# A change to a kernel

A Trainium2 kernel in Tile. Each change is traced through the code before it is run; then its result is given, and at the end why.

## The inputs

From the reference program:

~~~python
D_MODEL = 2048
BATCH = 1
SEQ = 256
DEPTH = 1
N_META = 16
POOL_WIDTH = D_MODEL // 2
POOL_WINDOWS = (2, 4, 8, 16)
N_POOL_GROUPS = len(POOL_WINDOWS)
POOL_GROUP_DIM = POOL_WIDTH // N_POOL_GROUPS
CONV_WIDTH = D_MODEL // 2
CONV_KERNEL = 31
D_FF = 4 * D_MODEL
IN_COLS = POOL_WIDTH + 2 * CONV_WIDTH + 2 * D_MODEL
RMS_EPS = 1e-6
LN_EPS = 1e-5
kernel_name = "hybrid_pool_conformer_gated_block"
_drawn_inputs = setup_inputs
def setup_inputs(seed: int = 0) -> dict:
    key = jax.random.key(seed)
    ks = jax.random.split(key, 24)
    f32 = jnp.float32
    n = lambda k, shape, s: jax.random.normal(k, shape, f32) * s
    gain = lambda k, shape: 1.0 + 0.05 * jax.random.normal(k, shape, f32)
    return {
        "x": jax.random.normal(ks[0], (BATCH, SEQ, D_MODEL), f32),
        "meta": n(ks[1], (N_META, D_MODEL), 1.0),
        "g_pre_mix": gain(ks[2], (DEPTH, D_MODEL)),
        "w_in": n(ks[3], (DEPTH, D_MODEL, IN_COLS), D_MODEL ** -0.5),
        "w_pool_grp": n(ks[4], (DEPTH, N_POOL_GROUPS, POOL_GROUP_DIM, POOL_GROUP_DIM), POOL_GROUP_DIM ** -0.5),
        "pool_scale": gain(ks[5], (DEPTH, POOL_WIDTH)),
        "w_pool_out": n(ks[6], (DEPTH, POOL_WIDTH, D_MODEL), POOL_WIDTH ** -0.5),
        "w_dw": n(ks[7], (DEPTH, CONV_KERNEL, CONV_WIDTH), CONV_KERNEL ** -0.5),
        "b_dw": n(ks[8], (DEPTH, CONV_WIDTH), 0.02),
        "conv_ln_g": gain(ks[9], (DEPTH, CONV_WIDTH)),
        "conv_ln_b": n(ks[10], (DEPTH, CONV_WIDTH), 0.02),
        "w_conv_out": n(ks[11], (DEPTH, CONV_WIDTH, D_MODEL), CONV_WIDTH ** -0.5),
        "w_o": n(ks[12], (DEPTH, D_MODEL, D_MODEL), D_MODEL ** -0.5),
        "g_post_mix": gain(ks[13], (DEPTH, D_MODEL)),
        "g_pre_mlp": gain(ks[14], (DEPTH, D_MODEL)),
        "w_up": n(ks[15], (DEPTH, D_MODEL, D_FF), D_MODEL ** -0.5),
        "w_down": n(ks[16], (DEPTH, D_FF, D_MODEL), D_FF ** -0.5),
        "g_post_mlp": gain(ks[17], (DEPTH, D_MODEL)),
    }
def setup_inputs(seed=0):
    import zlib
    import numpy as np
    out = dict(_drawn_inputs(seed))
    spreads = {}
    factors = {'b_dw': 3.682, 'conv_ln_b': 6.905}
    for name, (base, spread) in spreads.items():
        noise = np.random.default_rng([zlib.crc32(name.encode()), seed]).standard_normal(out[name].shape)
        drawn = base * np.exp(spread * noise) if base else spread * noise
        out[name] = __import__('jax').numpy.asarray(drawn.astype(out[name].dtype))
    for name, factor in factors.items():
        out[name] = (out[name] * factor).astype(out[name].dtype)
    return out
~~~

## The kernel

This version passes the check below. Parts that the changes do not touch are left out, as marked.

~~~python
from contextlib import ExitStack
import concourse.bass as bass
import concourse.tile as tile
from concourse import mybir
from concourse.masks import make_identity
from concourse._compat import with_exitstack
F32 = mybir.dt.float32
F32R = mybir.dt.float32r
I32 = mybir.dt.int32
AF = mybir.ActivationFunctionType
ALU = mybir.AluOpType
PSUM = bass.MemoryType.PSUM
P = 128
CK = 4
CW = 512
RMS_EPS = 1e-6
LN_EPS = 1e-5
class Plan:
# ... lines 19 to 25 left out
    def add(self, engine, cost, f, reads=(), writes=(), late=0.0):
        i = len(self.work)
        before = set()
        for b in reads:
            if b in self.writer:
                before.add(self.writer[b])
        for b in writes:
            before.update(self.readers.get(b, ()))
            if b in self.writer:
                before.add(self.writer[b])
        for b in reads:
            self.readers.setdefault(b, []).append(i)
        for b in writes:
            self.writer[b] = i
            self.readers[b] = []
        before.discard(i)
        self.work.append((engine, cost, f, sorted(before), late))
    def order(self):
        n = len(self.work)
        after = [[] for _ in range(n)]
        for i, (_, _, _, before, _) in enumerate(self.work):
# ... lines 47 to 49 left out
        for i, (engine, cost, _, _, _) in enumerate(self.work):
# ... lines 51 to 53 left out
        for i in reversed(range(n)):
            _, cost, _, _, late = self.work[i]
# ... lines 56 to 66 left out
        for _ in range(n):
# ... lines 68 to 76 left out
            e, cost, _, _, late = self.work[best]
# ... lines 78 to 96 left out
def hybrid_block(ctx: ExitStack, tc: tile.TileContext, ins: dict, out: bass.AP):
# ... lines 98 to 100 left out
    T, D = x.shape
    M = meta.shape[0]
    L = M + T
    NT = T // P
# ... lines 105 to 108 left out
    NG, GD, _ = w_grp.shape
# ... lines 110 to 119 left out
    FF = w_up.shape[1]
    PAD = TAPS - 1 - M
    assert PAD >= 0 and KP == KC == 8
    const = ctx.enter_context(tc.tile_pool(name="const", bufs=1))
    big = ctx.enter_context(tc.tile_pool(name="big", bufs=1))
    raws = ctx.enter_context(tc.tile_pool(name="raws", bufs=3))
    parts = ctx.enter_context(tc.tile_pool(name="parts", bufs=1))
    tmp = ctx.enter_context(tc.tile_pool(name="tmp", bufs=2))
# ... lines 128 to 134 left out
    def misc_tile(name):
        return psB.tile([P, CW], F32, tag="misc", name=name)
# ... lines 137 to 186 left out
    PF = 2 * CW
    NP = FF // PF
# ... lines 189 to 192 left out
    at = {"n": 0, "parts": 0}
# ... lines 194 to 200 left out
    def part_tile(tag, n, standing=False):
        key = f"{tag}{n % 3}"
        room = ready.pop(key) if key in ready else part_room(key, f"{tag}_{n}")
# ... lines 204 to 206 left out
    def open_chunk(loads=None):
        n = at["n"]
        at["n"] += 1
        src, (rows, width) = stream[n]
        raw = raws.tile([P, CK * CW], F32, tag="raw", name=f"raw_{n}")
        hi, lo = (part_tile(tag, at["parts"], n in standing_chunks) for tag in ("hi", "lo"))
        at["parts"] += 1
        flat, (raw, hi, lo) = raw, (t.rearrange("p (k c) -> p k c", k=rows) for t in (raw, hi, lo))
# ... lines 215 to 252 left out
    rb = const.tile([P, L], F32, name="rb")
# ... lines 254 to 313 left out
    for sign, base in ((1, 0), (-1, KD - 1)):
# ... lines 315 to 320 left out
        for _ in range(n):
# ... lines 322 to 357 left out
        src = x_in[:, t, sl]
        nc.scalar.activation(src, src, AF.Square, accum_out=ssq[:, t, b:b + 1])
# ... lines 360 to 366 left out
    def scale_roots():
# ... lines 368 to 374 left out
        sc["diag"] = [tmp.tile([P, L], F32R, tag="v", bufs=5, name=f"diag_{p}")
# ... lines 376 to 378 left out
        for t, at_, n in places:
            nc.vector.tensor_scalar_mul(hi[:, at_:at_ + n], ident[:, :n], r[:, t:t + 1])
        for t, at_, n in places:
# ... lines 382 to 384 left out
    def sum_rows(dst, parts):
        for n, part in enumerate(parts):
            nc.tensor.matmul(dst, ones, part, start=n == 0, stop=n == len(parts) - 1)
# ... lines 388 to 396 left out
    def mm2_high(acc, hi, act, k, cs, start, ts=slice(0, T), stop=False):
# ... lines 398 to 401 left out
    def mm2_low(acc, lo, act, k, cs, stop=False):
# ... lines 403 to 406 left out
        mm2_high(acc, hi, act, k, cs, first, stop=last)
        mm2_low(acc, lo, act, k, cs, stop=last)
# ... lines 409 to 430 left out
    def split(dst, k, src):
# ... lines 432 to 523 left out
    for _ in range(3):
# ... lines 525 to 551 left out
    GK = GD // P
# ... lines 553 to 568 left out
    def pool_items(g):
        w = 1 << g
        src = level(g - 1)[:, GK:, :] if g else z
        dst = level(g)
# ... lines 573 to 575 left out
        def add(q):
            at_ = first_col(g + q // GK) + lo_
            def f():
                nc.vector.tensor_add(dst[:, q:q + GK, at_:], src[:, q:q + GK, at_:],
                                     src[:, q:q + GK, at_ - w:L - w])
            return f
# ... lines 582 to 608 left out
        parts = []
# ... lines 610 to 668 left out
    after = []
# ... lines 670 to 742 left out
        dst = m[:, n * CK:(n + 1) * CK, :, t * P:(t + 1) * P]
# ... lines 744 to 775 left out
    later = {}
    class Norm:
# ... lines 778 to 785 left out
        def steps(self, t, last=None):
# ... lines 787 to 803 left out
    def square_of(src, norm, t, n, scale=1.0):
        junk = tmp.tile([P, CW], F32, tag="junk", bufs=1, name=f"sq_{norm}_{n}_{t}")
        nc.scalar.activation(junk, src, AF.Square, scale=scale, accum_out=norm[:, t, n:n + 1])
# ... lines 807 to 814 left out
    plan = Plan()
# ... lines 816 to 820 left out
    FORM_OF = {"3": SA4, "5": SA1, "6": SA2, "7": SA3}
    COLS_OF = {"P": 0, "R": 2}
    INTO = {"4": (1, 0), "2": (0, 0), "3": (0, 1), "5": (1, 1)}
    GIVES_O = {"1": [(0, 0, 1)], "6": [(0, 1, -1)], "7": [(1, 0, 1), (1, 1, -1)],
               "5": [(0, 1, 1)]}
    STEPS = "P2 X02 P1 P5 P3 P6 X03 R1 P7 X22 P4 X12 R3 R5 X13 R6 H R2 R7 X23 R4 X32 X33"
# ... lines 827 to 829 left out
    room_of[2] = raws.tile([P, CK * CW], F32, tag="raw", name="raw_o2")
# ... lines 831 to 836 left out
    steps = STEPS.split()
# ... lines 838 to 863 left out
    def loads_o():
        while wanted and free_rooms:
# ... lines 866 to 874 left out
            room = room_at[key] = free_rooms.pop(0)
# ... lines 876 to 881 left out
        src = source_o((0, COLS_OF[g] + 1))
# ... lines 883 to 890 left out
    def split_room(i, room, rows=CK, up=False):
        box, n, q = boxes.setdefault(i, {}), first_p + i, (first_p + i) % 3
        raw = room_of[room][:, :CK * CW]
# ... lines 894 to 903 left out
    def place_h1():
        later["h1"] = big.tile([P, NT, D], F32, tag="k8", bufs=2, name="h1")
# ... lines 906 to 908 left out
        plan.add("DVE", 2.22, lambda: nc.vector.tensor_add(a_, a_, b_),
                 reads=(f"raw{to}", f"raw{room}"), writes=(f"raw{to}",))
    def weights_o(i):
        s = steps[i]
        room = room_at[raw_key(s)]
# ... lines 914 to 930 left out
    def forms_o(f):
        dst, src, name = Sf[:, f[0], f[1]], A[:, f[0], f[1]], f"S{f[0]}{f[1]}"
        plan.add("ACT", 0.53, lambda: nc.scalar.copy(dst[:, :, 0, :], src), reads=("A",),
                 writes=(name,))
        plan.add("DVE", 0.62, lambda: nc.vector.tensor_sub(dst[:, :, 1, :], src,
                                                           f32(dst[:, :, 0, :])),
                 reads=("A", name), writes=(name,))
    def multiply(acc, box, form, start, stop, ks=range(CK)):
        for k in ks:
            for n, (a_, w_) in enumerate(((0, "hi"), (0, "lo"), (1, "hi"))):
# ... lines 941 to 944 left out
    begun = set()
    given = [0]
    gives = []
    def product_o(i):
        s = steps[i]
        q = (first_p + i) % 3
        parts_ = [f"hi{q}", f"lo{q}"]
        def add(bank, form, names, start, stop):
            begun.add(bank)
            plan.add("PE", 2.72, lambda: multiply(banks_o[bank], boxes[i], form, start, stop),
                     reads=parts_ + names, writes=(bank,))
        if s[0] == "X":
            n, kb = int(s[1]), int(s[2])
            for t in range(1 if i >= len(steps) - 2 else NT):
                bank = f"c{t}{n}"
                add(bank, m_block(t, kb), [f"m{kb}{t}"], bank not in begun, kb == 3)
            return
        g, n = s
        bank = "ab"["PR".index(g)] if n in "167" else "c%d%d" % (INTO[n][0], COLS_OF[g] + INTO[n][1])
        if n in A_OF:
            form, names = m_block(*A_OF[n]), []
        else:
            at_ = FORM_OF[n]
            form, names = (lambda k, a_: Sf[:, at_[0], at_[1], k, a_, :]), [f"S{at_[0]}{at_[1]}"]
        add(bank, form, names, n == "1" or bank not in begun, True)
        if n in GIVES_O:
# ... lines 971 to 973 left out
            assert all(j != j_ for j_, _, _ in gives)
            plan.add("ACT", 0.5, lambda: nc.scalar.copy(st, banks_o[bank]), reads=(bank,),
                     writes=(f"st{j}",))
        for t, c, sign in GIVES_O.get(n, ()):
            def f(name=f"c{t}{COLS_OF[g] + c}", add_=(nc.vector.tensor_add if sign > 0 else
                                                      nc.vector.tensor_sub)):
                add_(banks_o[name], banks_o[name], st)
            gives.append((j, f"c{t}{COLS_OF[g] + c}", lambda f=f, j=j, name=f"c{t}{COLS_OF[g] + c}":
                          plan.add("DVE", 0.62, f, reads=(f"st{j}",), writes=(name,))))
    def new_banks(make, *names):
        for name in names:
            def f(name=name):
                banks_o[name] = make(f"o_{name}")
            plan.add("PE", 0.0, f, writes=(name,) + (("mt0", "mt1") if make is misc_tile else ()))
    def m_last(t):
        f_pe, f_hi, f_lo = feature_steps(NB - 1, t, mt_of(NB - 1, t))
        plan.add("PE", 0.45, f_pe, writes=(f"mt{t}",))
        plan.add("ACT", 0.53, f_hi, reads=(f"mt{t}",), writes=(f"m3{t}",))
        plan.add("DVE", 0.62, f_lo, reads=(f"mt{t}", f"m3{t}"), writes=(f"m3{t}",))
    def load_g_mix():
        later["g_mix"] = g = big.tile([P, D], F32, tag="a", name="g_mix")
        nc.gpsimd.dma_start(g, ins["g_post_mix"].broadcast_to([P, D]))
    def evac_o(n, t, bank):
        plan.add("ACT", 0.65, lambda: square_of(banks_o[bank], norm1.ssq, t, n), reads=(bank,),
                 writes=("junk", f"ssq{t}"))
        plan.add("DVE", 0.62, lambda: last_factor(og[:, t, block(n)], banks_o[bank], n),
                 reads=(bank, "g_mix"), writes=(f"og{t}{n}",))
    new_banks(acc_tile, *(f"c{t}{n}" for n in range(NB - 1) for t in range(NT)))
    plan.add("DVE", 2.2, lambda: None, writes=[f"S{t}{h}" for t in range(2) for h in range(2)]
# ... lines 1003 to 1010 left out
    for i, s in enumerate(steps):
        for n in ((COLS_OF[s[0]], COLS_OF[s[0]] + 1) if s[0] in COLS_OF else (int(s[1]),)):
            last_step[n] = i
    for i, s in enumerate(steps):
        for w in range(max(i, 2), min(i + 3, len(steps))):
            if w not in boxes:
                weights_o(w)
        if s == "P1":
            new_banks(misc_tile, "a", "b")
        if s in ("R3", "R5", "X32", "X33") and "c03" not in made:
            made.append("c03")
            for t in range(NT):
                plan.add("PE", 0.0, lambda t=t: banks_o.update({f"c{t}3": acc_tile(f"o_c{t}3")}),
                         writes=(f"c{t}3", f"c{t}0"))
        product_o(i)
        for entry in list(gives):
            if entry[1] in begun:
                gives.remove(entry)
# ... lines 1029 to 1036 left out
        if i == max(last_step[n] for n in range(NB - 1)):
            for t in range(NT):
                plan.add("DVE", 0.4, lambda t=t: norm1.start(t), reads=(f"ssq{t}",),
                         writes=(f"v{t}",))
    assert not gives
    split_room(len(steps), room_at["U", 0], CK, True)
    at["parts"] = first_p + len(steps) + 1
    at["n"] += 3
    early = {}
    def split_early(n, tag, gone):
        raw = room_of[room_at["U", n]][:, :CK * CW]
        def high():
            early[n] = both = big.tile([P, 2, CK * CW], F32R, tag=tag, name=f"parts_up{n}")
            nc.scalar.copy(both[:, 0, :], raw)
        def low():
            nc.vector.tensor_sub(early[n][:, 1, :], raw, f32(early[n][:, 0, :]))
        name = f"raw{room_at['U', n]}"
# ... lines 1054 to 1056 left out
        plan.add("DVE", 2.22, low, reads=(name, f"early{n}"), writes=(f"early{n}",))
# ... lines 1058 to 1060 left out
    h1 = later["h1"]
    last_o = [banks_o["c03"], banks_o["c13"]]
    two = [boxes[len(steps) - 2], boxes[len(steps) - 1]]
    ups = [(boxes[len(steps)]["hi"], boxes[len(steps)]["lo"])]
# ... lines 1065 to 1067 left out
    def u2_tiles(t0, n, k0, nk):
        pt = misc_tile(f"ht_{t0}_{k0}").rearrange("p (k c) -> p k c", k=nk)
# ... lines 1070 to 1096 left out
    multiply(last_o[1], two[0], m_block(1, 2), False, False)
    multiply(last_o[1], two[1], m_block(1, 3), False, False, (0, 1))
    both(u2_tiles(0, 1, 0, CK))
    multiply(last_o[1], two[1], m_block(1, 3), False, True, (2, 3))
    square_of(last_o[1], norm1.ssq, 1, NB - 1)
    high, low = u2_tiles(0, 1, CK, CK)
    chain = norm1.steps(1)
# ... lines 1104 to 1106 left out
    for i, f in enumerate(chain[1:]):
# ... lines 1108 to 1113 left out
    def up_high(kc, t):
        for k in range(CK):
            for j, acc in enumerate(accs):
# ... lines 1117 to 1119 left out
    def up_low(kc):
        for k in range(CK):
            for j, acc in enumerate(accs):
# ... lines 1123 to 1152 left out
    A1, A2, S3, S1 = range(4)
    S2, S4 = 2, 3
    KH = PF // (2 * P)
    forms = []
    for b in range(2):
# ... lines 1158 to 1164 stand in the diff
    S2Q = S3Q
    def q_room(f):
        if f == S4Q and "s4" not in later:
            later["s4"] = tmp.tile([P, CW], F32, tag="junk", bufs=1, name="s4_q")
        return (later["s4"] if f == S4Q else F_raw[:, f, :]).rearrange("p (k t) -> p k t", k=KH)
    room_of = {}
    for b, tag in enumerate("ac"):
        room_of[b] = big.tile([P, CK * CW], F32, tag=tag, name=f"raw_{tag}")
# ... lines 1173 to 1205 stand in the diff
    def source(what, i):
        if what[0] == "U":
            h, pr, c = int(what[1]), "ab".index(what[2]), int(what[3])
            return columns(w_up, c * HALF[0], HALF[0], i * PF + h * CW + pr * HALF_CW, HALF)[0]
# ... lines 1210 to 1233 stand in the diff
            last_use[r] = n
    free_rooms = list(room_of)
    room_at = {}
    def load(r):
        src, (rows, width) = source(*r)
        room = room_at[r] = free_rooms.pop(0)
        ahead = len(room_at) <= 2
        plan.add("SP", 0.0 if ahead else 3.1, lambda: nc.sync.dma_start(
            room_of[room].rearrange("p (k c) -> p k c", k=rows), src),
            writes=(f"raw{room}",), late=len(room_at) if ahead else 3.6)
    def loads():
        while to_load and free_rooms:
            load(to_load.pop(0))
    split_at = {}
    first_n = at["parts"] - len(opened)
    slots = [(first_n + m_) % 3 for m_ in range(len(opened))]
    for m_, (hi_, lo_, _, _) in enumerate(opened):
        split_at[m_] = {"hi": hi_, "lo": lo_}
    FOURTH = 3
    wide_from = 1 + products.index("P5")
    oldest = [first_n % 3, (first_n + 1) % 3, (first_n + 2) % 3]
    oldest = oldest[len(opened):] + oldest[:len(opened)]
    before = {}
    for m_ in range(len(opened), len(products)):
        if m_ == wide_from:
            oldest.insert(0, FOURTH)
        slot = next(q for q in oldest if q != FOURTH or products[m_][0] != "U")
        oldest.remove(slot)
        oldest.append(slot)
        before[m_] = max((e for e, q in enumerate(slots) if q == slot), default=-1)
        slots.append(slot)
    def part_of(tag, m_, standing):
        if slots[m_] != FOURTH:
            return part_tile(tag, slots[m_], standing)
        if "pair" not in later:
            later["pair"] = big.tile([P, 2, CK * CW], F32R, tag="k8", bufs=2, name="fourth_pair")
        return later["pair"][:, HALVES.index(tag), :]
    def split_raw(m_, room, names):
        box = split_at[m_] = {}
        q = slots[m_]
        up = products[m_][0] == "U"
        rows = HALF[0] if up else CK
        raw = room_of[room].rearrange("p (k c) -> p k c", k=rows)
        def high():
            box["hi"] = part_of("hi", m_, up).rearrange("p (k c) -> p k c", k=rows)
            nc.scalar.copy(box["hi"], raw)
        def low():
            box["lo"] = part_of("lo", m_, up).rearrange("p (k c) -> p k c", k=rows)
            nc.vector.tensor_sub(box["lo"], raw, f32(box["hi"]))
        plan.add("ACT", 1.83, high, reads=names, writes=(f"hi{q}",))
        plan.add("DVE", 2.22, low, reads=names + [f"hi{q}"], writes=(f"lo{q}",))
# ... lines 1285 to 1291 stand in the diff
                plan.add("DVE", 2.22, lambda a_=room_of[rooms[0]][:, :CK * CW],
                         b_=room_of[rooms[1]][:, :CK * CW]: nc.vector.tensor_add(a_, a_, b_),
                         reads=names, writes=names[:1])
            elif what[:5] == "bring":
                src, (rows, _) = source(what[6:], raws_[0][1])
# ... lines 1297 to 1299 left out
            else:
                split_raw(at_, rooms[0], names)
            for r in raws_:
                if last_use[r] == done:
                    free_rooms.append(room_at[r])
            loads()
    last_use_order = list(uses)
# ... lines 1307 to 1309 left out
    box2 = {}
    def square_h1(t, n):
        return lambda: square_of(h1[:, t, block(n)], ssq2, t, n)
    def mean2():
        box2["v"] = v = tmp.tile([P, NT], F32, tag="tot", name="tot2")
        nc.vector.reduce_sum(v, ssq2, axis=mybir.AxisListType.X)
        nc.vector.tensor_scalar(v, v, 1.0 / D, RMS_EPS, op0=ALU.mult, op1=ALU.add)
    def root2():
        box2["q"] = tmp.tile([P, NT], F32, tag="rs", bufs=1, name="rs_q_2")
        nc.scalar.activation(box2["q"], box2["v"], AF.Sqrt)
    def diag2():
        rsqrt(r2, box2["q"], box2["v"])
        bits, p_bits = (x_.bitcast(I32) for x_ in (r2, p2))
        nc.vector.tensor_scalar(p_bits, bits, EXPONENT, None, op0=ALU.bitwise_and)
        box2["diag"] = tmp.tile([P, T], F32R, tag="junk", bufs=1, name="diag2")
        for t in range(NT):
            nc.vector.tensor_scalar_mul(box2["diag"][:, t * P:(t + 1) * P], ident, p2[:, t:t + 1])
    def eps_of_scaled():
        nc.vector.tensor_scalar(eps2.bitcast(I32), r2.bitcast(I32), MANTISSA, ONE,
                                op0=ALU.bitwise_and, op1=ALU.bitwise_or)
        for _ in range(2):
            nc.vector.tensor_mul(eps2, eps2, eps2)
# ... lines 1332 to 1338 stand in the diff
            both_, f32(both_), rb[:, None, :T].broadcast_to([P, 2 * CK, T])),
            reads=("rb",), writes=(f"u2{g // 2}",))
    def up_pair(h, pr, i, accs, acc_names, s_name, s_tile):
        box = {}
        def half(j):
            def f():
                box[j] = tmp.tile([P, T], F32, tag="v", bufs=5, name=f"half_{h}{pr}{j}_{i}")
                nc.scalar.copy(box[j], accs[j][:, :T])
            return f
        def total(j):
            def f():
                if j == 0:
                    box["s"] = s_tile().rearrange("p (j t) -> p j t", j=2)
                nc.vector.tensor_add(box["s"][:, j, :], box[j], accs[j][:, T:])
            return f
        for j in range(2):
            plan.add("ACT", 0.28, half(j), reads=(acc_names[j],), writes=(f"t{j}",))
            plan.add("DVE", 0.35, total(j), reads=(acc_names[j], f"t{j}"), writes=(s_name,))
        rest = (h, pr, i, s_name, box)
        if "rb" in plan.writer:
            relu_squared(*rest)
        else:
            unscaled.append(rest)
    unscaled = []
    def relu_squared(h, pr, i, s_name, box):
        ks = slice(2 * pr, 2 * pr + 2)
        def relu_times():
            s = box["s"]
            nc.vector.scalar_tensor_tensor(s, s, 0.0, rb[:, None, :T].broadcast_to([P, 2, T]),
# ... lines 1368 to 1370 left out
        if i == 0:
            plan.add("DVE", 0.62, relu_times, reads=(s_name, "rb"), writes=(s_name,))
# ... lines 1373 to 1381 left out
        if i < NP - 1 and h == 0:
            plan.add("ACT", 0.3, lambda: nc.scalar.copy(q_(S1Q), a_(A2)),
                     reads=(s_name,), writes=(f"q1{pr}",))
            plan.add("DVE", 0.35, lambda: nc.vector.tensor_sub(q_(S3Q), a_(A1), a_(A2)),
                     reads=(s_name,), writes=(f"q3{pr}",))
        elif i < NP - 1:
            plan.add("DVE", 0.35, lambda: nc.vector.tensor_sub(q_(S1Q), q_(S1Q), a_(A2)),
                     reads=(s_name, f"q1{pr}"), writes=(f"q1{pr}",))
        if at_step[0] >= free_from(h, i - 1):
            into_forms(h, pr, i, s_name, box)
        else:
            deferred.append((h, pr, i, s_name, box))
    deferred = []
    at_step = [0]
    def free_from(h, i):
# ... lines 1397 to 1403 stand in the diff
            return box["s"].rearrange("p j (f t) -> p f j t", f=2)[:, :n]
        if i < NP - 1 and h == 1:
            def a_(f):
                return box["s"][:, :, f * P:(f + 1) * P]
            plan.add("DVE", 0.35, lambda: nc.vector.scalar_tensor_tensor(
                q_room(S2Q)[:, ks], q_room(S3Q)[:, ks], -1.0, a_(A2), op0=ALU.mult,
                op1=ALU.subtract), reads=(s_name, f"q3{pr}"), writes=(f"q3{pr}",))
            plan.add("DVE", 0.35, lambda: nc.vector.tensor_add(
                q_room(S4Q)[:, ks], a_(A1), q_room(S2Q)[:, ks]),
                reads=(s_name, f"q3{pr}", "junk"), writes=(f"q4{pr}",))
        plan.add("ACT", 0.1 + 0.215 * n, lambda: nc.scalar.copy(dst(0), src()), reads=(s_name,),
                 writes=(A,))
        plan.add("DVE", 0.08 + 0.27 * n, lambda: nc.vector.tensor_sub(dst(1), src(), f32(dst(0))),
                 reads=(s_name, A), writes=(A + "l",))
        if i == NP - 1:
            return
        if h == 0 and pr == 1:
            split_form(0, S3, "S3", S3Q, "q3")
        if h == 1 and pr == 1:
            split_form(0, S1, "S1", S1Q, "q1")
            split_form(1, S2, "S2", S2Q, "q3")
            split_form(1, S4, "S4", S4Q, "q4")
    def split_form(b, f, name, q, q_name):
        G = forms[b]
        src = [f"{q_name}{pr}" for pr in range(2)] + ["junk"] * (q == S4Q)
        plan.add("ACT", 0.53, lambda: nc.scalar.copy(G[:, f, :, 0, :], q_room(q)),
                 reads=src, writes=(name,))
        plan.add("DVE", 0.62, lambda: nc.vector.tensor_sub(
            G[:, f, :, 1, :], q_room(q), f32(G[:, f, :, 0, :])),
# ... lines 1433 to 1439 stand in the diff
            assert all(4 * i_ + 2 * h_ + pr_ > n - 4 for h_, pr_, i_, _, _ in deferred)
            up_pair(h, pr, i, accs, acc_names, f"s{n % 4}",
                    lambda: s_rooms[n % 4])
    s_rooms = [g2.rearrange("p a l -> p (a l)")[:, :CW]]
    s_rooms += [pairs_room[:, n, :] for n in range(3)]
    HALF_OF = {f"{g}{n}": h for g in "PQ" for n, h in enumerate((0, 1, 1, 1, 0, 1, 0), 1)}
    last_reader = {}
    for e, (s, i) in enumerate(steps):
        if s[0] in "PQXY":
            last_reader[HALF_OF[s] if s in HALF_OF else AT[s][0], i] = e
    def act_names(h, f):
        if f in (A1, A2):
            return [f"A{h}{pr}{l}" for pr in range(2) for l in ("", "l")]
        name = {(0, S3): "S3", (0, S1): "S1", (1, S2): "S2", (1, S4): "S4"}[h, f]
        return [name, name + "l"]
    def down(acc, box, h, f, start, stop, cs=slice(0, CW)):
        for k in range(KH):
            for n, (a_, w_) in enumerate(((0, "hi"), (0, "lo"), (1, "hi"))):
                nc.tensor.matmul(acc, forms[h][:, f, k, a_, :], box[w_][:, k, cs],
                                 start=start and k == 0 and n == 0,
                                 stop=stop and k == KH - 1 and n == 2, skip_group_check=True)
# ... lines 1461 to 1473 stand in the diff
        src, dst, name = banks[bank], F(t, n), f"F{t}{n}"
        def f():
            if first_:
                nc.vector.tensor_scalar_mul(dst, src, float(sign))
# ... lines 1478 to 1486 stand in the diff
        h, pr, c = int(s[1]), "ab".index(s[2]), int(s[3])
        pair = [banks["u0"], banks["u1"]]
        for j in range(2):
            def f(j=j):
                for k in range(HALF[0]):
                    kk = c * HALF[0] + k
                    mm2(pair[j], split_at[m_]["hi"], split_at[m_]["lo"], u2, (k, kk),
                        slice(j * P, (j + 1) * P), kk == 0, kk == KD - 1)
# ... lines 1495 to 1533 stand in the diff
                kk = 3 * CK + k
                cs = slice(j * P, (j + 1) * P)
                if kk < KD - 1:
                    mm2(accs[j], hi, lo, u2, (k, kk), cs, False, False)
                else:
                    mm2_low(accs[j], lo, u2, (k, kk), cs)
                    mm2_high(accs[j], hi, u2, (k, kk), cs, False, stop=True)
        return f
    q0 = (first_n - 1) % 3
    for j in range(4):
        plan.add("PE", 1.36, last_of_first(j), reads=(f"hi{q0}", f"lo{q0}"),
                 writes=(Z[j],))
# ... lines 1546 to 1551 left out
    plan.add("DVE", 0.4, mean2, reads=("ssq2",), writes=("v2",))
    plan.add("ACT", 0.3, root2, reads=("v2",), writes=("q2",))
    plan.add("DVE", 1.7, diag2, reads=("q2", "v2"), writes=("diag2",))
    for pr in range(2):
        up_done(0, pr, 0, accs[2 * pr:2 * pr + 2], Z[2 * pr:2 * pr + 2])
    m_ = 0
    tail = len(products) - 3
    for at_step[0], (s, i) in enumerate(steps):
        for rest in [rest for rest in deferred if at_step[0] > free_from(rest[0], rest[2] - 1)]:
# ... lines 1561 to 1569 stand in the diff
        if s[:3] == "add":
            continue
        for w in range(m_, min(m_ + 4, len(products))):
            if before.get(w, -1) >= m_:
                break
            weights(w)
# ... lines 1576 to 1588 stand in the diff
        if (s, i) == ("U1b1", 1):
            plan.add("DVE", 0.9, eps_of_scaled, reads=("diag2",), writes=("eps2",))
    room_g, *rooms_h, room_f = (free_rooms.pop(0) for _ in range(NT + 2))
    g_mlp = room_of[room_g][:, :D]
    Fx = room_of[room_f][:, :CK * CW].rearrange("p (t n c) -> p t n c", t=NT, n=2)
    plan.add("SP", 3.1, lambda: nc.sync.dma_start(g_mlp, ins["g_post_mlp"].broadcast_to([P, D])),
             writes=(f"raw{room_g}",), late=2.0)
    for t in range(NT):
# ... lines 1597 to 1603 stand in the diff
        half_ = c0 // (D // 2)
        c0, c1 = c0 - half_ * D // 2, c1 - half_ * D // 2
        room = Fx[:, t] if half_ else F_raw[:, 2 * t:2 * t + 2]
        return room.rearrange("p n c -> p (n c)")[:, c0:c1]
    def sum_of_squares(t, n):
        src, name = tokens_of(t, n)
        plan.add("ACT", 0.65, lambda: square_of(src, norm3.ssq, t, n), reads=(name,),
                 writes=("junk", f"ssq{t}{n}"))
    def times_g(t, n):
        src, name = tokens_of(t, n)
# ... lines 1614 to 1620 stand in the diff
        plan.add("DVE", 0.4, lambda: norm3.start(t, eps2[:, t:t + 1]),
                 reads=["eps2"] + [f"ssq{t}{n}" for n in range(NB - 1)], writes=(f"v{t}",))
    for t in range(NT):
# ... lines 1624 to 1633 stand in the diff
            pieces.remove(aside)
        def operands(c0, c1):
            dst = dst_of(t, c0, c1)
# ... lines 1637 to 1642 left out
        for n, (c0, c1) in enumerate(pieces):
            def f(n=n, c0=c0, c1=c1, queue=(nc.sync, nc.scalar)[(n + (aside is not None)) % 2]):
                if aside and n == 0:
                    later["aside"] = scaled_aside()
# ... lines 1647 to 1650 left out
                if aside and n == 1:
                    nc.sync.dma_start(*later["aside"])
            cols = [(c0, c1)] + [aside] * (aside is not None and n == 0)
            plan.add("DVE", 0.7, f, reads=[f"out{t}{b}" for a0, a1 in cols
                                           for b in range(a0 // CW, (a1 - 1) // CW + 1)]
                     + [f"r{t}", f"raw{rooms_h[t]}"])
    def last_of(w, s, t):
        h, n = AT[s]
        name, f = LAST_BANK[n, t], (A1, A2)[t]
        plan.add("PE", 2.72, lambda: down(banks[name], split_at[w], h, f, False, True),
                 reads=half_names(w) + act_names(h, f), writes=(name,))
    last_of(m_, "X2", 0)
    before_last(0)
    ends = [(m_ + 1, "X3"), (m_ + 2, "X4")]
# ... lines 1665 to 1668 left out
    plan.add("DVE", 1.5, lambda: norm3.finish(0), reads=("v0", f"ssq0{NB - 1}"), writes=("r0",))
    last_of(m_, "X2", 1)
    before_last(1)
    last_ssq = const.tile([P, 2], F32, name="last_ssq")
    half_v = const.tile([P, 1], F32, name="half_v")
    for e, cs in enumerate(col_halves):
# ... lines 1675 to 1684 stand in the diff
                                                           (NB - 1) * CW + cs.stop])
            v, q, r = norm3.v[:, 1], norm3.q[:, 1], norm3.r[:, 1]
            if e == 0:
# ... lines 1688 to 1691 left out
            nc.scalar.activation(q, last_ssq[:, 1:2], AF.Sqrt, scale=1.0 / D, bias=v)
            nc.vector.scalar_tensor_tensor(half_v, last_ssq[:, 1:2], -0.5 / D, half_v,
                                           op0=ALU.mult, op1=ALU.add)
# ... lines 1695 to 1701 stand in the diff
    plan.emit()
_INS = ["x", "meta", "g_pre_mix", "w_in", "w_pool_grp", "pool_scale", "w_pool_out", "w_dw",
        "b_dw", "conv_ln_g", "conv_ln_b", "w_conv_out", "w_o", "g_post_mix", "g_pre_mlp",
# ... lines 1705 to 1721 left out
~~~

## The check

Each version is built for the chip and then run in the instruction-level simulator with its race detector on. The run must end, and the outputs must be finite and agree with the reference within bounds. A version can fail by a data race, a semaphore race, a deadlock, NaN or inf, wrong values, a read of memory that it has not written, or a refusal by the build. The simulator fills memory that was never written with NaN and refuses most reads of bytes that still belong to an earlier tile. Tile gives a tile its slot at its first write; tiles of one tag take their slots in the order in which the code first writes them, while other ready work may be reordered; a deadlock over slots is found when the kernel is built.

## Change 1, to the kernel above

~~~diff
--- before.py
+++ after.py
@@ -1158,7 +1158,7 @@
         room = big.tile([P, b * LINE + KD * T], F32R, tag=f"s{b}", name=f"forms_{b}")
         forms.append(room[:, b * LINE:].rearrange("p (f k a t) -> p f k a t", f=4, k=KH, a=2))
     F_raw = big.tile([P, 8, CW], F32, tag="k8", bufs=2, name="F_raw")
-    F_AT = {(0, 1): 1, (1, 0): 2, (1, 1): 3, (0, 3): 4, (1, 2): 5, (1, 3): 6}
+    F_AT = {(0, 1): 1, (0, 0): 2, (1, 1): 3, (0, 3): 4, (0, 2): 5, (1, 3): 6}
     def F(t, n):
         return F_raw[:, F_AT[t, n], :]
     S3Q, S1Q, S4Q = 0, 7, 8
@@ -1173,33 +1173,37 @@
     for b in range(3):
         room_of[2 + b] = raws.tile([P, CK * CW], F32, tag="raw", name=f"raw_m{b}")
     banks = {"u0": acc_tile("bank_u0"), "u1": acc_tile("bank_u1")}
-    Z = ("zp1", "zp2", "zq1", "zq2")
+    Z = ("ap", "zp", "aq", "zq")
     for j in range(4):
         banks[Z[j]] = accs[j]
-    banks["a"] = misc_tile("bank_a")
-    banks["b"] = misc_tile("bank_b")
+    banks["bp"] = misc_tile("bank_bp")
+    banks["bq"] = misc_tile("bank_bq")
     ov = out[0].rearrange("(t p) d -> p t d", p=P)
     plan = Plan()
     FIRST_PIECE = "U1a0 U1a1 U1b0 R U1b1"
     PIECE = "U1b1"
-    PLAIN = "X3 P1 U0a0+ X1 U0a1+ X4 U0b0+ U0b1+ U1a0+ P5 add:P P6 U1a1+ P3 X2 P7 U1b0+ P4 P2"
-    BLOCKS = "P1 U0a0+ U0a1+ Q1 P5 P6 add:P P3 P7 P2 P4 Q5 U0b0+ U0b1+ Q3 Q6 add:Q U1a0+ U1a1+ Q7 U1b0+ Q2 Q4"
-    MODES = [PLAIN] + [BLOCKS] * (NP - 2)
+    EVEN = "P1 U0a0+ U0a1+ Q1 P5 P6 add:P P3 P7 P2 P4 Q5 U0b0+ U0b1+ Q3 Q6 add:Q U1a0+ U1a1+ Q7 U1b0+ Q2 Q4"
+    ODD = "P3 U0a0+ U0a1+ Q3 P2 P4 add:P P7 P6 P5 P1 Q2 U0b0+ U0b1+ Q4 Q7 add:Q U1a0+ U1a1+ Q6 U1b0+ Q5 Q1"
     LAST_PIECE = "Y1 U1b1 X1 Y3 Y2 Y4 X2 X3 X4"
     steps = []
     for i in range(NP):
-        text = ((FIRST_PIECE if i == 0 else PIECE) + " " + MODES[i] if i < NP - 1 else
+        text = ((FIRST_PIECE if i == 0 else PIECE) + " " + (EVEN, ODD)[i % 2] if i < NP - 1 else
                 LAST_PIECE)
         steps += [(s[:-1], i + 1) if s[-1] == "+" else (s, i) for s in text.split()]
     told = [s for s in steps if s[0] != "R" and s[0][:3] != "add"]
     products = [s for s, _ in told]
     col_halves = [slice(h * HALF_CW, (h + 1) * HALF_CW) for h in range(2)]
-    RAW_OF = {"P1": "B11", "P5": "B11", "P6": "B11", "P4": "B11", "P3": "B22", "P7": "B12",
-              "P2": "B21", "Q1": "X1", "Q5": "X1", "Q6": "X1", "Q4": "X1", "Q3": "X4",
-              "Q7": "X3", "Q2": "X2"}
-    SUM_FOR = {"P6": ("B11", "B22"), "P4": ("B11", "B21"), "Q6": ("X1", "X4"), "Q4": ("X1", "X2")}
-    BRINGS = {"P1": ("B11", "B12"), "Q1": ("X1", "X3"), "add:P": ("B12", "B22"),
-              "add:Q": ("X3", "X4")}
+    BLOCK = {"P": ("B11", "B12", "B21", "B22"), "Q": ("X1", "X3", "X2", "X4")}
+    RAW_OF, SUM_FOR, BRINGS, SPLIT_WITH = ([{}, {}] for _ in range(4))
+    for g, (b11, b12, b21, b22) in BLOCK.items():
+        for odd, by in enumerate(((b11, b21, b22, b11, b11, b11, b12),
+                                  (b11, b21, b22, b21, b12, b22, b22))):
+            RAW_OF[odd].update({f"{g}{n}": raw for n, raw in enumerate(by, 1)})
+        SUM_FOR[0].update({g + "6": [(b11, b22)], g + "4": [(b11, b21)]})
+        SUM_FOR[1].update({g + "4": [(b22, b11), (b21, b22)]})
+        BRINGS[0].update({g + "1": (b11, b12), "add:" + g: (b12, b22)})
+        BRINGS[1].update({g + "3": (b22, b12), "add:" + g: (b12, b11)})
+        SPLIT_WITH[1].update({g + "4": g + "7"})
     AT = {"B11": (0, 0), "B12": (0, 1), "B21": (1, 0), "B22": (1, 1),
           "Y1": (0, 0), "Y2": (1, 0), "Y3": (0, 1), "Y4": (1, 1),
           "X1": (0, 2), "X2": (1, 2), "X3": (0, 3), "X4": (1, 3)}
@@ -1210,24 +1214,32 @@
         h, n = AT[what]
         return columns(w_down, (i * 2 + h) * KH, KH, n * CW)[0]
     def raw_of(s, i):
-        return (RAW_OF.get(s, s), i)
+        return (RAW_OF[i % 2].get(s, s), i)
     uses = []
+    number = {}
+    for s, i in steps:
+        if s != "R" and s[:3] != "add":
+            number[s, i] = len(number)
     m_ = 0
     for s, i in steps:
         if s == "R":
             continue
         if m_ >= len(opened):
-            if s in SUM_FOR:
-                uses.append((m_, "sum", [(r, i) for r in SUM_FOR[s]]))
-            if s in RAW_OF or s[:3] != "add":
-                uses.append((m_, "split", [raw_of(s, i)]))
-            if s in BRINGS:
-                to, what = BRINGS[s]
-                uses.append((m_, "bring " + what, [(to, i)]))
+            odd = i % 2
+            ahead_ = SPLIT_WITH[odd].get(s)
+            if ahead_:
+                uses.append((m_, "split", [raw_of(ahead_, i)], number[ahead_, i]))
+            for two in SUM_FOR[odd].get(s, ()):
+                uses.append((m_, "sum", [(r, i) for r in two], None))
+            if s[:3] != "add" and s not in SPLIT_WITH[odd].values():
+                uses.append((m_, "split", [raw_of(s, i)], m_))
+            if s in BRINGS[odd]:
+                to, what = BRINGS[odd][s]
+                uses.append((m_, "bring " + what, [(to, i)], None))
         m_ += s[:3] != "add"
     last_use = {}
     to_load = []
-    for n, (_, _, raws_) in enumerate(uses):
+    for n, (_, _, raws_, _) in enumerate(uses):
         for r in raws_:
             if r not in last_use:
                 to_load.append(r)
@@ -1285,7 +1297,7 @@
     def weights(m_):
         while uses and uses[0][0] <= m_:
             done = len(last_use_order) - len(uses)
-            at_, what, raws_ = uses.pop(0)
+            _, what, raws_, at_ = uses.pop(0)
             rooms = [room_at[r] for r in raws_]
             names = [f"raw{r}" for r in rooms]
             if what == "sum":
@@ -1332,7 +1344,7 @@
         nc.vector.reciprocal(eps2, eps2)
         nc.vector.tensor_scalar(eps2, eps2, RMS_EPS, None, op0=ALU.mult)
     def rows2():
-        sum_rows(banks["b"][:, :T], [box2["diag"]])
+        sum_rows(banks["bq"][:, :T], [box2["diag"]])
     def scale_u2(g):
         both_ = u2[:, g * CK:(g + 1) * CK].rearrange("p k a t -> p (k a) t")
         plan.add("DVE", 2.22, lambda: nc.vector.tensor_mul(
@@ -1397,7 +1409,7 @@
         return max(last_reader.get((h_, i), -1) for h_ in range(h + 1))
     def into_forms(h, pr, i, s_name, box):
         G, A, ks = forms[h], f"A{h}{pr}", slice(2 * pr, 2 * pr + 2)
-        n = 2 if h or i == NP - 1 or "X1" in MODES[i] else 1
+        n = 2 if h or i == NP - 1 else 1
         def dst(part):
             return G[:, A1:A1 + n, ks, part, :]
         def src():
@@ -1433,7 +1445,7 @@
             reads=src + [name], writes=(name + "l",))
     def up_done(h, pr, i, accs, acc_names):
         if i == 0:
-            t, n = ((0, 1), (1, 0), (1, 1), (1, 2))[2 * h + pr]
+            t, n = ((0, 1), (0, 0), (1, 1), (0, 2))[2 * h + pr]
             up_pair(h, pr, i, accs, acc_names, f"F{t}{n}", lambda: F(t, n))
         else:
             n = 4 * i + 2 * h + pr
@@ -1461,13 +1473,14 @@
     FORM = {"P1": (0, A1), "P2": (1, A1), "P3": (1, S4), "P4": (1, A2), "P5": (0, S1),
             "P6": (1, S2), "P7": (0, S3)}
     FORM.update({"Q" + s[1]: f for s, f in FORM.items()})
-    BANK_OF = {"6": "a", "7": "a", "4": "a", "5": "b", "3": "b"}
+    BANK_OF = dict(zip("1674532", "aaaabbz"))
     COL0 = {"P": 0, "Q": 2}
-    GIVES = {"6": (0, 1, -1), "7": (1, 1, -1), "4": (1, 0, 1), "5": (1, 1, 1), "3": (0, 1, 1)}
+    GIVES = ({"1": (0, 0, 1), "6": (0, 1, -1), "7": (1, 1, -1), "5": (1, 1, 1)},
+             {"6": (0, 0, -1), "7": (0, 1, 1), "4": (1, 1, 1), "3": (1, 1, -1)})
     given = set()
     begun = set()
     def bank_of(s):
-        return BANK_OF.get(s[1]) or f"z{s[0].lower()}{s[1]}"
+        return BANK_OF[s[1]] + s[0].lower()
     def give(bank, t, n, sign=1):
         first_ = (t, n) not in given
         given.add((t, n))
@@ -1478,9 +1491,9 @@
             else:
                 (nc.vector.tensor_add if sign > 0 else nc.vector.tensor_sub)(dst, dst, src)
         plan.add("DVE", 0.62, f, reads=(bank, name), writes=(name,))
-    def merge(dst, src, t, n, add_):
-        plan.add("DVE", 0.62, lambda: add_(banks[dst], F(t, n), banks[src]),
-                 reads=(src, f"F{t}{n}"), writes=(dst,))
+    def merge(bank, t, n):
+        plan.add("DVE", 0.62, lambda: nc.vector.tensor_add(banks[bank], F(t, n), banks[bank]),
+                 reads=(bank, f"F{t}{n}"), writes=(bank,))
     def half_names(m_):
         return [f"hi{slots[m_]}", f"lo{slots[m_]}"]
     def product_up(m_, s, i):
@@ -1495,39 +1508,27 @@
             plan.add("PE", 2.72, f, reads=half_names(m_) + [f"u2{c}"], writes=(f"u{j}",))
         if c == 1:
             up_done(h, pr, i, pair, ("u0", "u1"))
-    FIRST_BANK = {(2, 0): "zq2", (2, 1): "zq1", (3, 0): "a", (3, 1): "b"}
-    LAST_BANK = {(0, 0): "zp2", (0, 1): "b", (1, 0): "a", (1, 1): "zp1",
-                 (2, 0): "zq2", (2, 1): "u1", (3, 0): "u0"}
+    LAST_BANK = {(0, 0): "zp", (0, 1): "ap", (1, 0): "bp", (1, 1): "u0",
+                 (2, 0): "zq", (2, 1): "aq", (3, 0): "bq"}
     def product_plain(m_, s, i):
         h, n = AT[s]
         for t, f in ((0, A1), (1, A2)):
-            name = (FIRST_BANK if i == 0 else LAST_BANK)[n, t]
+            name = LAST_BANK[n, t]
             plan.add("PE", 2.72, lambda t=t, f=f, name=name: down(
-                banks[name], split_at[m_], h, f, h == 0 and (i == 0 or name in ("a", "b", "zp1")), True),
+                banks[name], split_at[m_], h, f, h == 0 and name == "u0", True),
                 reads=half_names(m_) + act_names(h, f), writes=(name,))
-            if h == 1 and (n, t) not in ((0, 0), (2, 0)) and (i == 0 or n < 2):
+            if h == 1 and n < 2 and name != "ap":
                 give(name, t, n)
     def product_block(m_, s, i):
         h, f = FORM[s]
         bank = bank_of(s)
-        start = s[1] in "65" or bank not in begun and bank != "zq2"
+        start = bank not in begun
         begun.add(bank)
         plan.add("PE", 2.72, lambda: down(banks[bank], split_at[m_], h, f, start, True),
                  reads=half_names(m_) + act_names(h, f), writes=(bank,))
-        if s[1] in GIVES:
-            t, n, sign = GIVES[s[1]]
+        if s[1] in GIVES[i % 2]:
+            t, n, sign = GIVES[i % 2][s[1]]
             give(bank, t, n + COL0[s[0]], sign)
-    def merge_first():
-        for g, room, name in (("p", S3Q, "q3"), ("q", S1Q, "q1")):
-            dst, src, held = banks[f"z{g}2"], banks[f"z{g}1"], F_raw[:, room, :]
-            names = (f"{name}0", f"{name}1")
-            plan.add("ACT", 0.53, lambda held=held, src=src: nc.scalar.copy(held, src),
-                     reads=(f"z{g}1",), writes=names)
-            plan.add("DVE", 0.62, lambda dst=dst, held=held: nc.vector.tensor_add(dst, dst, held),
-                     reads=(f"z{g}2",) + names, writes=(f"z{g}2",))
-        give("zp1", 0, 1, -1)
-        give("zp1", 1, 0)
-        give("zp1", 1, 1, -1)
     def last_of_first(j):
         def f():
             for k in range(CK):
@@ -1561,9 +1562,9 @@
             deferred.remove(rest)
             into_forms(*rest)
         if s == "R":
-            plan.add("PE", 0.9, rows2, reads=("diag2",), writes=("b",))
-            plan.add("DVE", 0.4, lambda: nc.vector.tensor_copy(rb[:, :T], banks["b"][:, :T]),
-                     reads=("b",), writes=("rb",))
+            plan.add("PE", 0.9, rows2, reads=("diag2",), writes=("bq",))
+            plan.add("DVE", 0.4, lambda: nc.vector.tensor_copy(rb[:, :T], banks["bq"][:, :T]),
+                     reads=("bq",), writes=("rb",))
             for rest in unscaled:
                 relu_squared(*rest)
             continue
@@ -1576,13 +1577,12 @@
         if m_ >= tail:
             break
         if i == NP - 1 and (s[0] != "U" or s == "U1b1") and "merged" not in later:
-            later["merged"] = merge_first()
+            later["merged"] = True
+            merge("zq", 0, 2)
+            merge("bq", 0, 3)
         {"U": product_up, "X": product_plain, "P": product_block, "Y": product_plain,
          "Q": product_block}[s[0]](m_, s, i)
         m_ += 1
-        if (s, i) == ("U1b1", NP - 1):
-            merge("u0", "zq1", 0, 3, nc.vector.tensor_sub)
-            merge("u1", "zq1", 1, 2, nc.vector.tensor_add)
         if (s, i) == ("U1b1", 0):
             for g in range(KD // CK):
                 scale_u2(g)
@@ -1597,7 +1597,7 @@
         plan.add("SP", 3.1, lambda t=t: nc.sync.dma_start(room_of[rooms_h[t]][:, :D], kept[:, t]),
                  reads=("h1",), writes=(f"raw{rooms_h[t]}",), late=2.0)
     def tokens_of(t, n):
-        if (t, n) in ((0, 1), (1, 0), (1, 1)):
+        if (t, n) in ((0, 0), (0, 1), (1, 1)):
             return F(t, n), f"F{t}{n}"
         return banks[LAST_BANK[n, t]], LAST_BANK[n, t]
     def dst_of(t, c0, c1):
@@ -1614,7 +1614,8 @@
         plan.add("DVE", 0.62, lambda: nc.vector.tensor_mul(
             dst_of(t, n * CW, (n + 1) * CW), src, g_mlp[:, block(n)]),
             reads=(name, f"raw{room_g}"), writes=[f"out{t}{n}"] + (
-                ["q30", "q31", "S3"] if (t, n) == (0, 0) else [name] if n < 2 else [f"raw{room_f}"]))
+                ["q30", "q31", "S3"] if (t, n) == (0, 0) else ["F00"] if (t, n) == (1, 0) else
+                [name] if n < 2 else [f"raw{room_f}"]))
     def before_last(t):
         sum_of_squares(t, NB - 2)
         times_g(t, NB - 2)
@@ -1624,10 +1625,10 @@
         for n in range(NB - 2):
             sum_of_squares(t, n)
             times_g(t, n)
+    ENDS = ("u1", "u0")
     for e, cs in enumerate(col_halves):
-        plan.add("DVE", 0.35, lambda e=e, cs=cs: nc.vector.tensor_sub(
-            banks["ab"[e]][:, cs], F(1, 3)[:, cs], banks["zq1"][:, cs]), reads=("zq1", "F13"),
-            writes=("ab"[e],))
+        plan.add("DVE", 0.35, lambda e=e, cs=cs: nc.vector.tensor_copy(
+            banks[ENDS[e]][:, cs], F(1, 3)[:, cs]), reads=("F13",), writes=(ENDS[e],))
     def finish_down(t, cuts, aside=None):
         pieces = list(zip(cuts, cuts[1:]))
         if aside:
@@ -1675,10 +1676,10 @@
         for w, s in ends:
             h = AT[s][0]
             plan.add("PE", 1.36, lambda w=w, h=h, e=e, cs=cs: down(
-                banks["ab"[e]][:, cs], split_at[w], h, A2, False, h == 1, cs),
-                reads=half_names(w) + act_names(h, A2), writes=("ab"[e],))
+                banks[ENDS[e]][:, cs], split_at[w], h, A2, False, h == 1, cs),
+                reads=half_names(w) + act_names(h, A2), writes=(ENDS[e],))
         def half_done(e=e, cs=cs):
-            s_ = banks["ab"[e]][:, cs]
+            s_ = banks[ENDS[e]][:, cs]
             junk = tmp.tile([P, CW], F32, tag="junk", bufs=1, name=f"sq_last_{e}")
             nc.scalar.activation(junk[:, cs], s_, AF.Square, accum_out=last_ssq[:, e:e + 1])
             nc.vector.tensor_mul(Fx[:, 1, 1, cs], s_, g_mlp[:, (NB - 1) * CW + cs.start:
@@ -1695,7 +1696,7 @@
             nc.vector.reciprocal(r, q)
             nc.vector.scalar_tensor_tensor(q, r, half_v, r, op0=ALU.mult, op1=ALU.mult)
             nc.vector.scalar_tensor_tensor(r, q, 1.5, r, op0=ALU.add, op1=ALU.mult)
-        plan.add("DVE", 1.2, half_done, reads=("ab"[e], "v1"),
+        plan.add("DVE", 1.2, half_done, reads=(ENDS[e], "v1"),
                  writes=("junk", "v1", f"raw{room_f}", "out13") + (("r1",) if e else ()))
     finish_down(0, range(0, D + 1, CW))
     finish_down(1, (0, CW, D // 2, D // 2 + CW, D - HALF_CW, D), (CW, D // 2))
~~~

### Trace

1. Hunks in order.
   - `F_AT` renames scratch blocks 2 and 5 to (0,0) and (0,2).
   - `Z` and the banks become ap, zp, aq, zq, bp, bq.
   - EVEN and ODD replace PLAIN and BLOCKS.
   - `RAW_OF`, `SUM_FOR`, `BRINGS` and `SPLIT_WITH` get a parity, and `uses` carries a split target.
   - `rows2` moves to bq.
   - `into_forms` takes n = 1 for h = 0, except in the last piece.
   - Piece 0 scratch becomes F01, F00, F11, F02.
   - `GIVES` and `BANK_OF` are rewritten, with banks that live across pieces.
   - `merge_first` goes and two merges stay.
   - `LAST_BANK`, `tokens_of`, `times_g` and `ENDS` are remapped.

2. Even algebra. The forms are S3 = A11-A21, S1 = A21-A22, S2 = A21-A11-A22, S4 = A12+S2. The lines that execute a bring are left out. The sums add, and reading a bring as an add closes the removed scheme, so T4 = B11+B12+B22+B21. Then C00 = P1+P2, C01 = -P1-P6+P5+P3, C10 = P1+P6+P7+P4, C11 = -P1-P6-P7+P5. In piece 0, `a` takes P1 (F00 += a), P6 (F01 -= a), P7 (F11 -= a), P4; `b` takes P5 (F11 += b), P3; `z` takes P2. So C00 = F00+z, C01 = F01+b, C10 = a, C11 = F11.

3. Odd piece: do gives of banks still holding piece 0 spoil F? P3 gives F11 -= b, P4 gives F11 += a, P7 gives F01 += a, P6 gives F00 -= a, then P5 and P1 only accumulate. With end totals a and b, C00 is off by -a, C01 by +a, C11 by a-b. The next even piece adds a+P1 to F00, subtracts a+P1+P6 from F01, adds b+P5 to F11 and subtracts a+P1+P6+P7 from it. All three offsets vanish. NP = 8192/1024 = 8, so pieces 0 to 6 are blocks and piece 6 is even; the last block piece leaves no offset.

4. Odd weights. P3 splits B22, then B22 += B12. At P4's turn P7 splits B22 (B12+B22), B22 += B11, B21 += B22, and P4 splits the full sum. P2 already split B21. P6 splits B22 = B11+B12+B22. `add:P` makes B12 += B11 for P5; P1 splits untouched B11. These are the operands of step 2.

5. Raw rooms, five of them. At P4 the held ones are B22, X4, B21, B11, B12. B21 is freed by that split, X2 comes in, and the count is five; B22, B12, B11 are freed at P6, P5, P1. Loads follow first use, so the next needed block is always next to load.

6. Part slots. Does the early split of P7 respect `before`? Numbering gives wide_from = 9. Piece 1 is 25 U1b1, 26 P3, 27 U0a0, 28 U0a1, 29 Q3, 30 P2, 31 P4, 32 P7. The rotation gives before[29] = 25, before[30] = 26, before[31] = 27, before[32] = 28. At m_ = 28, `weights(31)` is allowed and also runs `split_raw(32)`. It writes hi and lo of the slot that product 28 has not yet read in the plan.

7. Second place: before[39] = 34 for Q4 and before[40] = 36 for Q7. `weights(39)` runs at m_ = 36 and splits 40 before product 36 is planned. The rotation repeats in pieces 3 and 5. Neither early split takes FOURTH, the one persistent pair, where the overwrite would be plain.

8. Does this change values? `product_up` and `down` read `split_at[m_]`, whose box holds product 28's own tile. `part_tile` pops a prepared room or calls `part_room`; their bodies are left out, so that each call makes a new tile of that tag is the expected reading. The new tile then waits for release of the old one, which depends on all its accessors, product 28 included though emitted later. Product 28 needs only split 28, u2 and its u banks, none behind split 32, so it can be issued as ready work and no cycle shows. Were the room one shared tile, values would be wrong; this is the main risk.

9. Form updates. In odd pieces Q1 is the last h = 0 reader, so entries defer to the next U1b1 step, where they run in append order. At U1a1 the deferred numbers 4i and 4i+1 exceed 4i-2, satisfying the assert. h = 0 A2 is read only in piece 7, where n is 2.

10. Piece 0 scratch. F00 holds h = 0, pr = 1. At i = 0 `free_from` is -1, so nothing is deferred; its readers precede P1's give, whose write of F00 orders after them by name. Every (t,n) used by `GIVES` is in `F_AT`.

11. Bank starts. `rows2` leaves bq outside `begun`, so Q5 starts it after the rb copy. The two merges precede Y1, write fp32 in place, and have one PSUM and one SBUF input. The bits of zq and bq are set by earlier matmuls; the Trainium skill's PSUM page says vector writes leave them, so piece 7 accumulates on the merged data.

12. Ends. Y3 opens u0 with start, Y4 gives it to F11. F13 is then copied to halves of u1 and u0, ordered by bank name. The u products wrote all 512 columns (T = 256, both halves), so accumulation without start adds to the copy. aq is (1,2), bq (0,3), ap (1,0), matching `tokens_of`.

13. Output places. (1,0) writes F_raw block 2, which is F00; the write names F00, so it follows the reads for (0,0). (0,1) and (1,1) are in place in blocks 1 and 3.

14. Weighing. The algebra, bits and end mapping close. The riskiest access is the early split into slots of products 28 and 36; `split_at[m_]` with separate tiles and release after all accessors is expected to close it. A slot deadlock or wrong values there remain the alternatives. The forecast is a pass, with moderate confidence.

Verdict before the run: it passes the check (chance of passing: 66 in 100).

### Result

The version deadlocked.

~~~text
DeadlockException: Deadlock detected!
Tile hi_0_5427 (needed by I-5428, InstTensorCopy from kernel.py::1291) is waiting for a slot of tag 'hi0' of pool 'parts' (bufs=1); all of that tag's slots are held by hi_0_5400.
If the tiles on a line above must be live at the same time, raise bufs= for their tag or give some of them another tag.
  line 1719, in kernel: with tile.TileContext(nc) as tc:
~~~

## Trying a fix

`hi_0_5427`, needed by the ACT copy in `high`, waits for the slot that `hi_0_5400` holds. The likely pair is products 28 and 32, or 36 and 40. `weights(31)` passes its gate with `before[31]` = 27 at `m_` = 28, and the `SPLIT_WITH` entry makes it split 32 too, although `before[32]` = 28. That split becomes the plan's writer of the slot, so product 28, the old tile's reader, is emitted behind it. The copy is thus placed ahead of the read that must free its slot, possibly ahead of work which that read needs; step 8 took this for harmless. `weights(39)` repeats it with 34 against 36. The gate must cover each target that a turn splits. Raising `before` once covers all odd pieces and keeps ODD and its sums.

~~~diff
--- before.py
+++ after.py
@@ -1275,4 +1275,7 @@
         before[m_] = max((e for e, q in enumerate(slots) if q == slot), default=-1)
         slots.append(slot)
+    for turn, what, _, target in uses:
+        if what == "split":
+            before[turn] = max(before[turn], before[target])
     def part_of(tag, m_, standing):
         if slots[m_] != FOURTH:
~~~

`before[31]` becomes 28 and `before[39]` becomes 36, so the two early splits enter the plan at `m_` = 29 and 37, after the readers of their slots, and the emitted order frees each slot first. Outside the `SPLIT_WITH` turns the splits target their own turn and keep their gates. The order of `uses`, the raw rooms and the operands are unchanged. A second slot cycle through left-out lines, or a value fault hidden so far, remains possible. Chance of passing: 80 in 100.

The patched version passed the check.

The run confirms that the deadlock is gone once both splits wait for their slots' readers. It does not show which pair the message meant, and the patched version was not run on a chip. The patch cures the fault and keeps ODD and its sums. In piece 1 it gives up planning the splits of turns 31 and 39, those of products 32 and 40 included, before products 28 and 36, and the same holds in pieces 3 and 5. The bodies of `part_room` and of most of `Plan.order` are left out, so the dependence that closed the cycle cannot be read from the printed code.

## Why change 1 failed

The rule comes from Tile and from `bufs=1`: a slot is released only after all accessors of its old tile. A plan that emits those accessors ahead of the new tile's first write frees the slot in order. A reader emitted behind that write has to be moved ahead of it, which works only if nothing that the reader needs waits behind the write. Before the change each turn split only its own product, so the test of `before` for that turn named the right reader. `Plan.add` orders by name, in the order of its calls, and could not recover a reader added late.

On a chip. The build stops while the instructions are being ordered, so no program exists and nothing reaches a chip.

The trace in hindsight. Steps 6 and 7 found the place: `weights(31)` "also runs `split_raw(32)`" before product 28 is planned. Step 8 closed it wrongly with "Product 28 needs only split 28, u2 and its u banks, none behind split 32". In the plan, `product_up` reads the names in `half_names(m_)`, and `before.add(self.writer[b])` ties them to their latest writer, split 32. Step 8 relied on reordering to lift the old tile's readers past the new tile's first write without checking the order that the plan emits. Step 14 named a slot deadlock as an alternative but ranked it below a pass. The patched version changes only the gate and passes, which fits the order found in steps 6 and 7.

To carry over. When a change fills a buffer ahead of its turn, compare that buffer's own last user with the point where the fill is planned, not only the last user of the item that triggers it. In a planner that tracks by slot name, check which writer a later reader is tied to.
